# Trunk of an mLSTM layer and an HGRN layer with feed-forward blocks

A Trainium2 kernel in Tile, and a series of changes to it. Each change is traced through the code, then its result is given.

The kernel streams fp32 weights through `raw` tiles, splits each into a high part `wh` and a low part `wl`, and multiplies them with split activations on TensorE into PSUM. The `Side` object steps generators between the main products, so heads, norms and the early preparation of weight squares are traced among the chunks. `prepare_early` loads a square into four `praw` tiles, subtracts blocks in place on VectorE and stores the result in a row of `tscr`; the tiles borrow `yt` tags of `keep` or `p` tags of a layer pool. `claim` closes a group of four `yt` tags and waits until its loan has ended before `slot` writes the head outputs there. Tile derives semaphores and slot waits from the accesses, while `pin` and `late` keep chosen instructions in program order.

## The inputs

The reference program's inputs, by name, type and shape:

~~~text
x: float32 [1, 256, 2048]
norm_mix_g: float32 [2, 2048]
norm_ffn_g: float32 [2, 2048]
mlstm_w_in: float32 [1, 2048, 6176]
mlstm_b_gate: float32 [1, 32]
mlstm_head_g: float32 [1, 2048]
mlstm_w_out: float32 [1, 2048, 2048]
hgrn_w_in: float32 [1, 2048, 10240]
hgrn_lb: float32 [2, 2048]
hgrn_head_g: float32 [1, 2048]
hgrn_w_out: float32 [1, 2048, 2048]
ffn_w_up: float32 [2, 2048, 11008]
ffn_conv_w: float32 [2, 3, 5504]
ffn_conv_b: float32 [2, 5504]
ffn_w_down: float32 [2, 5504, 2048]
final_g: float32 [2048]
~~~

## The kernel

This version passes the check below. Parts that the changes do not touch are left out, as marked.

~~~python
from contextlib import ExitStack
import numpy as np
import concourse.bass as bass
import concourse.tile as tile
from concourse import mybir
F32 = mybir.dt.float32
F32R = mybir.dt.float32r
I32 = mybir.dt.int32
AF = mybir.ActivationFunctionType
ALU = mybir.AluOpType
PSUM = bass.MemoryType.PSUM
P = 128
T = 256
D = 2048
KT = D // P
FT = 5504 // P
FA = 22
FB = FT - FA
AH = 8
BH = 16
EPS = 1e-6
QSCALE = 128 ** -0.5
BIG = 1.0e4
NEG = -3.0e38
_COLS = [
# ... lines 26 to 32 left out
NPP = _n
STEP = 1.9
SPREAD = 2.4
LOOK = 3
RAW = 3
WB = 4
MORE = 2
MIX = 5
LEAD = 48
TEMP = 3
GATES = 4 * AH
SEVEN = (1, 2, 3, 4, 6, 7, 8, 9), (1, 2, 3, 4, 5, 6, 7)
EARLY = 4
END = 3
SCRATCH = 4096
SEVEN_MIX = (2, 4, 6)
QUAD = 32
TMS = (0, 4, 8, 11, 15, 18, 21)
LEVELS = (1, 2, 4, 8, 16, 32, 64)
FINE = 5
C_ID, C_MF, C_MB, C_SUM, C_LV = 0, 128, 384, 640, 768
NCST = C_LV + FINE * QUAD
def trunk_kernel(ctx, tc, xT, x_d, fg_d, pp_d, cst_d, w_gate, w_first, w_aq, w_ak, w_av, w_ao, w_aout, w_ao2,
# ... lines 56 to 58 left out
    keep = ctx.enter_context(tc.tile_pool(name="keep", bufs=1))
    wpool = ctx.enter_context(tc.tile_pool(name="wpool", bufs=1))
    ev = ctx.enter_context(tc.tile_pool(name="ev", bufs=1))
    psm = ctx.enter_context(tc.tile_pool(name="psm", bufs=4, space=PSUM))
    psa = ctx.enter_context(tc.tile_pool(name="psa", bufs=4, space=PSUM))
    pp = keep.tile([P, NPP], F32, name="pp")
    cst = keep.tile([P, NCST], F32, name="cst")
    ones = keep.tile([P, T], F32, name="ones")
    pad = keep.tile([P, 8], F32, name="pad")
    hmx = keep.tile([P, 2], F32, name="mhalf")
    hm = keep.tile([P, 2, D], F32, name="hm")
    ident = cst[:, C_ID:C_ID + P]
    def col(name, i):
        o = OFF[name] + i
        return pp[:, o:o + 1]
    def aux(name):
        return psa.tile([P, 512], F32, tag="aux", name=name)
    class Side:
        def __init__(self):
            self.now, self.jobs = 0.0, []
        def push(self, gen):
            self.jobs.append([gen, self.now])
        def step(self, job):
            try:
                job[1] = self.now + (next(job[0]) or STEP)
            except StopIteration:
                self.jobs.remove(job)
        def tick(self, dt):
            self.now += dt
            for job in list(self.jobs):
                if job[1] <= self.now:
                    self.step(job)
        def until(self, ready):
            while not ready():
                assert self.jobs
                for job in list(self.jobs):
                    self.step(job)
        def drain(self):
            self.until(lambda: not self.jobs)
    side, held = Side(), []
    class Chunk:
        def __init__(self, kind, src, nk, x, done, before=None, last=False, swap=(), first=False, paced=False):
            self.last, self.swap, self.first, self.paced = last, swap, first, paced
            self.kind, self.src, self.nk, self.x, self.done, self.before = kind, src, nk, x, done, before
            self.width = {"fm": 256, "tm": 512, "st": 512}[kind]
    pin = tc.keep_in_program_order
    turns = dict(w=0, t=0, busy=0)
    def load_raw(src, b0, b1, start=nc.sync.dma_start):
        raw = wpool.tile([P, 2048], F32, tag="raw", bufs=RAW, name="raw")
        start(raw[:, :b1 - b0], src[:, b0:b1])
        return raw
    def split_weights(chunks):
        def parts(r, m, pin=lambda ins: ins, more=None):
            where, bufs = wpool, WB
            if more is not None:
                turns["w"] += 1
                if turns["w"] % 3 == 0:
                    where, bufs = more, MORE
            wh, wl = (where.tile([P, 1024], F32R, tag=n, bufs=bufs, name=n) for n in ("wh", "wl"))
            pin(act.copy(wh[:, :m], r))
            turns["low"] = pin(dve.tensor_tensor(wl[:, :m], r, wh[:, :m].bitcast(F32), ALU.subtract)).ins.name
            return wh, wl
        first, loaded = chunks[0], []
        raws = first.load(loaded, chunks[1])
        for k in range(KT):
            if k == 0:
                first.x(0, pin)
            wh, wl = parts(raws[k], 512, pin)
            if k:
                first.x(k, pin)
            yield wh, wl, 1
        for ch in chunks[1:]:
            if ch.kind == "st":
                yield from split_squares(ch, parts)
                continue
            total = ch.nk * ch.width
            for b0 in range(0, total, 2048):
                b1 = min(total, b0 + 2048)
                raw = loaded.pop(0) if loaded else load_raw(ch.src, b0, b1, late if ch.paced else nc.sync.dma_start)
                for c0 in range(0, b1 - b0, 1024):
                    m = min(1024, b1 - b0 - c0)
                    at = b0 + c0 if ch is chunks[1] else total
                    if at == 0:
                        first.gate()
                    if at < LOOK * 1024:
                        wh, wl = parts(raw[:, c0:c0 + m], m, pin)
                    elif ch is chunks[2] and b0 == c0 == 0:
                        wh, wl = parts(raw[:, c0:c0 + m], m, first.behind_v)
                    else:
                        wh, wl = parts(raw[:, c0:c0 + m], m)
                    if at == (LOOK - 1) * 1024:
                        first.sums()
                    yield wh, wl, m // ch.width
    def temporary(pool_, name):
        ff = pool_.name == "ff"
        return pool_.tile([P, 1536], F32, tag="avc" if ff else name, bufs=TEMP if ff else 2, name=name)
    def split_squares(ch, parts):
        units, raws, kept = (ch.nk + 1) // 2, {}, {}
        side.until(lambda: all(ch.waits))
        def raw(u):
            if u not in raws and u < units:
                n = 1536 if u in ch.stored else min(2048, 1024 * ch.nk - 2048 * u)
                raws[u] = load_raw(ch.src, 2048 * u, 2048 * u + n)
# ... lines 162 to 166 left out
        def combine(u):
            r, T = raw(u), temporary(ch.pool, "T")
            B11, B22, B21, B12 = (r[:, j * 512:(j + 1) * 512] for j in range(4))
            T2, T3, T4 = (T[:, j * 512:(j + 1) * 512] for j in range(3))
            for x, y, out in ((B12, B22, T3), (B12, B11, B12), (B22, B12, T2), (B21, T2, T4)):
                dve.tensor_tensor(out, x, y, ALU.subtract)
            kept[u] = T
        for u in range(units):
            r = raw(u)
            yield *parts(r[:, 0:1024], 1024, more=ch.pool), 1
            if u + 1 in ch.seven and u + 1 not in ch.stored:
                combine(u + 1)
            if u in ch.seven:
# ... lines 180 to 184 left out
    def banks():
        return [psm.tile([P, 512], F32, tag="mm", name="mm") for _ in range(2)]
# ... lines 187 to 191 left out
        def product(ps, x, w, stop):
            (xh, xl), (wh, wl) = x, w
            for i, (a, b) in enumerate(((xh, wh), (xh, wl), (xl, wh))):
                pe.matmul(ps, a, b, start=id(ps) not in begun, stop=stop and i == 2)
                begun.add(id(ps))
        def half(x, t):
            return x[:, t * P:(t + 1) * P], x[:, T + t * P:T + (t + 1) * P]
        def block(p, i):
            return tuple(w[:, i * 512:(i + 1) * 512] for w in p)
# ... lines 201 to 234 left out
            def products(*them):
                for ps, x, w in them:
                    product(ps, x, w, u == last and ps in psm_)
                    side.tick(0.65)
            def piece():
                fetch()
                q = ready.pop(0)[:2]
                return block(q, 0), block(q, 1)
# ... lines 243 to 264 left out
    def stream(chunks):
        pieces = split_weights(chunks)
        ready = []
        def fetch():
            p = next(pieces, None)
            if p is not None:
                ready.append(p)
        for _ in range(LOOK):
            fetch()
        for ch in chunks:
# ... lines 275 to 313 left out
            ch.done(ps)
    def split(dst, src, gcol, pin=lambda ins: ins):
        pin(act.activation(dst[:, 0:T], src, AF.Copy, scale=gcol))
        pin(dve.scalar_tensor_tensor(dst[:, T:2 * T], src, gcol, dst[:, 0:T].bitcast(F32), ALU.mult, ALU.subtract))
    def fm_sum(mp, ps, dst):
        b = mp.tile([P, T], F32, tag="b", bufs=3, name="b")
        act.copy(b, ps[:, T:2 * T])
        dve.tensor_tensor(dst, ps[:, 0:T], b, ALU.add)
    def fm_scaled(mp, ps, R, dst, scale=None):
        fm_sum(mp, ps, dst)
        if scale is None:
            dve.tensor_tensor(dst, dst, R, ALU.mult)
        else:
            dve.scalar_tensor_tensor(dst, dst, scale, R, ALU.mult, ALU.mult)
    def late(dst, src):
        tc.keep_in_program_order(nc.sync.dma_start(dst, src))
    class Norm:
        def __init__(self, gname, goff):
            self.g, self.o = gname, goff
            self.xs, self.rc_, self.R_ = [None] * KT, None, None
        def take(self, k, src, g=None, *pin):
            self.xs[k] = keep.tile([P, 2 * T], F32R, tag=f"xt{k}", name=f"xt{k}")
            split(self.xs[k], src, col(self.g, self.o + k) if g is None else g, *pin)
        def squares(self, c, pin=lambda ins: ins):
            if c == 0:
                self.ss = ev.tile([P, 2, 4], F32, tag="ss8", bufs=2, name="ss8")
            cs = slice(512 * c, 512 * c + 512)
            for t in range(2):
                square(hm[:, t, cs], self.ss[:, t, c:c + 1], pin)
        def total(self, pin=lambda ins: ins):
            ss = self.ss
            pin(dve.tensor_tensor(ss[:, :, 0:2], ss[:, :, 0:2], ss[:, :, 2:4], ALU.add))
            pin(dve.tensor_tensor(ss[:, :, 0:1], ss[:, :, 0:1], ss[:, :, 1:2], ALU.add))
        def add(self, c):
            self.squares(c)
            side.push(self.turn(c))
        def turn(self, c):
# ... lines 351 to 353 left out
            for k0 in (4 * c, 4 * c + 2):
                pz = psm.tile([P, 512], F32, tag="mm", name="pz") if held else aux("pz")
# ... lines 356 to 366 left out
        def finish(self):
            sums = [self.ss[:, t, 0:1] for t in range(2)]
            rc = ev.tile([P, 2], F32, tag="rc", bufs=2, name="rc")
            for t in range(2):
                dve.tensor_scalar(rc[:, t:t + 1], sums[t], 1.0 / D, EPS, ALU.mult, ALU.add)
            pool.tensor_tensor(rc, rc, hmx, ALU.pow)
            self.rc_ = rc
        def spread(self):
            dg = ev.tile([P, T], F32, tag="dg", bufs=1, name="dg")
# ... lines 376 to 380 left out
            self.R_ = ev.tile([P, T], F32, tag="R", bufs=2, name="R")
            act.copy(self.R_, pr[:, 0:T])
        @property
        def R(self):
            side.until(lambda: self.R_ is not None)
            return self.R_
        @property
        def rc(self):
            side.until(lambda: self.rc_ is not None)
            return self.rc_
        def x(self, k):
            side.until(lambda: self.xs[k] is not None)
            return self.xs[k]
    class FinalNorm:
        def begin(self, mp):
            small = mp.tile([P, 64], F32, name="fss")
            self.ss = small[:, 0:8].rearrange("p (a b) -> p a b", a=2)
            self.rc = small[:, 8:10]
        def load(self):
            self.g = [keep.tile([P, 512], F32, tag=f"xt{c}", name=f"fg{c}") for c in range(4)]
            for c in range(4):
                pool.dma_start(self.g[c], fg_d[:, c * 512:(c + 1) * 512].broadcast_to([P, 512]))
        def add(self, c):
            cs = slice(512 * c, 512 * c + 512)
            for t in range(2):
                square(hm[:, t, cs], self.ss[:, t, c:c + 1])
            side.push(self.scale(c))
# ... lines 408 to 417 left out
        def half(self, ps, t):
# ... lines 419 to 424 left out
            last = keep.tile([P, 512], F32, tag=f"xt{4 + t}", name="fl")
# ... lines 426 to 435 left out
    def square(src, total, pin=lambda ins: ins):
        jk = ev.tile([P, 512], F32, tag="jk", bufs=1, name="jk")
        pin(act.activation(jk, src, AF.Square, accum_out=total))
    def head_scale(ss, width):
        rs = ev.tile([P, 2], F32, tag="rs", bufs=6, name="rs")
        dve.tensor_scalar(rs, ss, 1.0 / width, EPS, ALU.mult, ALU.add)
        pool.tensor_tensor(rs, rs, hmx, ALU.pow)
        return rs
    def project(wsrc, nk, x, norm):
        def done(c):
            def f_(ps):
                for t in range(2):
                    h = hm[:, t, 512 * c:512 * c + 512]
                    dve.tensor_tensor(h, h, ps[t], ALU.add)
                if norm is not None:
                    norm.add(c)
            return f_
        return [Chunk("tm", wsrc(c), nk, x, done(c)) for c in range(4)]
    def slot(j, name, more=None):
        where = keep if j < KT else more
        return where.tile([P, 2 * T], F32R, tag=f"yt{j}", name=f"{name}{j}")
    def token_sums(mp, i, a, b, S, last=None):
        m = 384 if last else 512
        sx = mp.tile([P, 2 * m], F32R, tag=f"sx{i}", name="sx")
        for i, (x, y, op) in enumerate(((a[:, P:T], b[:, P:T], ALU.add), (a[:, P:T], a[:, 0:P], ALU.subtract),
                                        (S[:, 0:P], a[:, 0:P], ALU.subtract), (b[:, 0:P], S[:, 2 * P:3 * P], ALU.subtract))):
            dve.tensor_tensor(S[:, i * P:(i + 1) * P], x, y, op)
        act.copy(sx[:, 0:m], S[:, 0:m])
        dve.tensor_tensor(sx[:, m:2 * m], S[:, 0:m], sx[:, 0:m].bitcast(F32), ALU.subtract)
        if last:
            act.copy(last[0], S[:, m:512])
            dve.tensor_tensor(last[1], S[:, m:512], last[0].bitcast(F32), ALU.subtract)
        return [(sx[:, i * P:(i + 1) * P], sx[:, m + i * P:m + (i + 1) * P]) for i in range(m // P)] + ([last] if last else [])
    def pair(src, nk, c0, x, sums, norm, seven):
        def part(t, c):
            o = 512 * (c0 + c)
            return hm[:, t, o:o + 512]
        def mid(ps):
            P1, P6, P7, P5 = ps
            u = ev.tile([P, 512], F32, tag="jk", bufs=1, name="u")
# ... lines 476 to 484 left out
        def done(ps):
            for c in range(2):
                for t in range(2):
                    h = part(t, c)
                    dve.tensor_tensor(h, h, ps[2 * t + c], ALU.add)
                if norm is not None and c == 0:
                    norm.add(c0)
            if norm is not None:
                side.push(second())
        def second():
            yield 3.0
            norm.add(c0 + 1)
        ch = Chunk("st", src, nk, x, done)
        ch.mid, ch.seven, ch.sums = mid, seven, sums
        ch.stored, ch.waits, ch.pool, ch.ends, ch.rest = {}, (), None, False, False
        return ch
    order = mybir.DependencyInfo(mybir.DependencyClass.NoSync, mybir.DependencyReason.DATA)
    def behind(ins, name):
        tc.add_manual_dep(ins.ins, name, order, reason="order")
        return ins
    def subtract(blocks, pause, place=lambda ins: ins):
        B11, B22, B21, B12 = blocks
        for x, y, out in ((B12, B22, B22), (B12, B11, B12), (B11, B22, B11), (B21, B11, B21)):
            while turns["busy"]:
                yield 0.6
            place(dve.tensor_tensor(out, x, y, ALU.subtract))
            yield pause
    def prepare(tiles, todo, first, period, finished):
        loaded = []
        def load(i):
            if i < len(todo):
                r = tiles(i)
                for j in range(2):
                    late(r[j], todo[i][0][:, j * 1024:(j + 1) * 1024])
                loaded.append(r)
        yield first
        load(0)
        for i, (_, dst) in enumerate(todo):
            yield period / 2
            load(i + 1)
            yield from subtract([loaded[i][j // 2][:, j % 2 * 512:(j % 2 + 1) * 512] for j in range(4)], period / 24)
            for j in range(2):
                nc.sync.dma_start(dst[:, j * 1024:(j + 1) * 1024], loaded[i][j])
            yield period / 3
        finished.append(True)
    early = ([], []), ([], [])
    lent, closed = set(), set()
    def prepare_early(layer, places):
        todo, finished = early[layer]
        left, running = list(todo), [True] * len(places)
        closed.clear()
        def one(k, place, first, period):
            yield first
            while left and k not in closed:
                lent.add(k)
                src, dst = left.pop(0)
                r = [place(j) for j in range(4)]
                for j in range(4):
                    late(r[j], src[:, j * 512:(j + 1) * 512])
                yield period * 0.6
                yield from subtract(r, 0.6, lambda ins: behind(ins, turns["low"]))
                for j in range(4):
                    nc.sync.dma_start(dst[:, j * 512:(j + 1) * 512], r[j])
                lent.discard(k)
                yield period * 0.4 - 2.4
            running.pop()
            if not running:
                finished.append(True)
        for p in places:
            side.push(one(*p))
    def in_pool(mp, first, period):
        return -1, lambda j: mp.tile([P, 512], F32, tag=f"p{j}", name="praw"), first, period
    def in_slots(k, first, period):
        return k // 4, lambda j: keep.tile([P, 512], F32, tag=f"yt{k + j}", name="praw"), first, period
    def claim(j):
        closed.add(j // 4)
        while j // 4 in lent:
            yield 0.6
    def store(ch, src, u, todo):
        ch.stored[u] = tscr[turns["t"]]
        turns["t"] += 1
        todo.append((src[:, 2048 * u:2048 * (u + 1)], ch.stored[u]))
    def mixed(w, w2, x, norm, close, layer=None):
        c0, _, _, c3 = project(lambda c: w[c // 3], KT, x, norm)
        op, SX, first = ExitStack(), {}, c0.done
        def sums(u):
            side.until(lambda: u in SX)
            return SX[u]
        two = pair(w2, KT, 1, x, sums, norm, SEVEN_MIX)
        if layer is not None:
            for u in SEVEN_MIX:
                store(two, w2, u, early[layer][0])
# ... lines 577 to 585 left out
        def done(ps):
            side.drain()
            close()
            two.pool = op.enter_context(tc.tile_pool(name="op", bufs=1))
            two.pool.tile([P, LEAD], F32, name="lead")
            first(ps)
            side.push(token())
        c0.done, c3.before = done, op.close
        return [c0, two, c3]
    def mlstm(norm, nxt):
        YT = [None] * KT
        H = 64
        stack, startup = ExitStack(), ExitStack()
        sp = startup.enter_context(tc.tile_pool(name="sp", bufs=1))
        gx = sp.tile([P, KT + KT * T], F32, name="gx")
        wg = sp.tile([P, KT * GATES], F32, name="wg")
# ... lines 602 to 604 left out
        def load(loaded, follower):
            raws = [keep.tile([P, 512], F32, tag=f"yt{k}", name=f"raw{k}") for k in range(KT)]
            def w(k):
                pin(nc.sync.dma_start(raws[k], w_first[:, k * 512:(k + 1) * 512]))
            def x(q, a, b):
                q.dma_start(gx[:, a:b], xT[:, a:b])
            x(nc.scalar, 0, KT + T)
            x(nc.scalar, KT + T, KT + 2 * T)
            w(0)
            w(1)
            for k in range(2, KT, 2):
                pin(nc.sync.dma_start(gx[:, KT + k * T:KT + (k + 2) * T], xT[:, KT + k * T:KT + (k + 2) * T]))
                w(k)
                w(k + 1)
            late(wg, w_gate)
            for b in (0, 2048):
                r = wpool.tile([P, 2048], F32, tag="raw", bufs=RAW, name="raw")
                loaded.append(r)
                for c in (0, 1024):
                    late(r[:, c:c + 1024], follower.src[:, b + c:b + c + 1024])
            for c in range(2):
                for t in range(2):
                    late(hm[:, t, c * 1024:(c + 1) * 1024], x_d[t, :, c * 1024:(c + 1) * 1024])
            late(cst[:, 0:C_LV], cst_d[:, 0:C_LV])
            late(pp, pp_d)
            return raws
        def first_x(k, pin=None):
            if pin is not None:
                norm.take(k, hx[:, k], gx[:, k:k + 1], pin)
            return norm.xs[k]
        def begin():
            c = stack.enter_context(tc.tile_pool(name="cols", bufs=1))
            box["cc"] = c.tile([P, 2, H], F32, name="cc")
            box["emn"] = c.tile([P, 2, H], F32, name="emn")
            mp = box["mp"] = stack.enter_context(tc.tile_pool(name="ml", bufs=1))
            box["V"] = [mp.tile([P, 2, 2, 258], F32R, name=name) for name in ("Vh", "Vl")]
            for i, v in enumerate(box["V"]):
                for t in range(2):
                    pool.tensor_copy(v[:, t, :, 256:258], pad[:, 4 * i:4 * i + 4].rearrange("p (a b) -> p a b", a=2))
        def gates(gs):
            with tc.tile_pool(name="gt", bufs=1) as gp:
                R = norm.R
                gz = gp.tile([P, T], F32, name="gz")
# ... lines 648 to 651 left out
                xf = gp.tile([H, T], F32, tag="xf", name="xf")
                e = gp.tile([H, T], F32, name="e")
                u = gp.tile([H, T], F32, tag="u", name="u")
                l = gp.tile([H, T], F32, tag="l", name="l")
                lf = gp.tile([H, T], F32, name="lf")
# ... lines 657 to 666 left out
                B = gp.tile([H, T], F32, tag="l", name="B")
# ... lines 668 to 674 left out
                C = gp.tile([H, T + 2], F32, name="C")
                M = gp.tile([H, T + 2], F32, tag="u", name="M")
                m = gp.tile([H, T], F32, tag="xf", name="m")
# ... lines 678 to 698 left out
        def two_parts(ps, name, scale=None):
            z = box["mp"].tile([P, T], F32, tag="qk", bufs=2, name="qk")
            zs = box["mp"].tile([P, 2 * T], F32R, tag=name, bufs=2, name=name)
            fm_scaled(box["mp"], ps, norm.R, z, scale)
            act.copy(zs[:, 0:T], z)
            dve.tensor_tensor(zs[:, T:2 * T], z, zs[:, 0:T].bitcast(F32), ALU.subtract)
            return zs
        def weights(hd):
            mp, cc = box["mp"], box["cc"]
            Mb = mp.tile([P, 2, T], F32, tag="Mb", bufs=2, name="Mb")
            for dr in range(2):
                r = dr * 32 + hd
                pool.dma_start(Mb[:, dr], mscr[r:r + 1].broadcast_to([P, T]))
            W = mp.tile([P, 768], F32, tag="W", bufs=2, name="W")
            for lo, hi, s, dr, t0, mk in segs:
                cs = cc[:, s, dr * 32 + hd:dr * 32 + hd + 1]
                dve.scalar_tensor_tensor(W[:, lo:hi], Mb[:, dr, t0:t0 + hi - lo], cs, mk, ALU.subtract, ALU.max)
            act.activation(W, W, AF.Exp, scale=-1.0)
            return W
        def head(st, j):
            mp, emn = box["mp"], box["emn"]
            hd = 2 * st["pr"] + j
            turns["busy"] += 1
            q, k, V, W = st["q"][j], st["k"][j], st["V"], st["W"][j]
            S = aux("S")
# ... lines 724 to 728 left out
            Wh = mp.tile([P, 768], F32R, tag="Wh", bufs=2, name="Wh")
            Wl = mp.tile([P, 768], F32R, tag="Wl", bufs=2, name="Wl")
            act.copy(Wh, W)
            dve.tensor_tensor(Wl, W, Wh.bitcast(F32), ALU.subtract)
            yield 3.9
            y = mp.tile([P, 2, T], F32, tag="y", bufs=2, name="y")
            for t, dr, terms in ((0, 0, ((0, 0),)), (0, 1, ((384, 0), (512, 1))),
# ... lines 736 to 738 left out
                for i, (w, v) in enumerate(parts):
                    pe.matmul(pn[:, 0:258], w, v, start=(i == 0), stop=(i == len(parts) - 1))
                rd = mp.tile([P, 1], F32, tag="rd", bufs=4, name="rd")
                act.activation(rd, pn[:, 256:257], AF.Abs)
                dve.tensor_tensor(rd, rd, emn[:, t, dr * 32 + hd:dr * 32 + hd + 1], ALU.max)
                dve.reciprocal(rd, rd)
                if dr == 0:
# ... lines 746 to 749 left out
            ss = mp.tile([P, 2], F32, tag="ss", bufs=2, name="ss")
            for t in range(2):
                jk = ev.tile([P, 512], F32, tag="jk", bufs=1, name="jk")
                act.activation(jk[:, 0:T], y[:, t], AF.Square, accum_out=ss[:, t:t + 1])
            st["y"][j] = (y, head_scale(ss, 256))
            turns["busy"] -= 1
        def finish(st):
            for j in range(2):
                while st["y"][j] is None:
                    yield
                y, rs = st["y"][j]
                yield from claim(2 * (2 * st["pr"] + j))
                turns["busy"] += 1
                pz = aux("pz")
                for t in range(2):
                    dve.scalar_tensor_tensor(y[:, t], y[:, t], rs[:, t:t + 1], st["sg"][:, t, j * T:(j + 1) * T],
                                             ALU.mult, ALU.mult)
                yield
                for t in range(2):
                    for v in range(2):
                        pe.transpose(pz[:, v * T + t * P:v * T + (t + 1) * P], y[:, t, v * P:(v + 1) * P], ident)
                for v in range(2):
                    i = 2 * (2 * st["pr"] + j) + v
                    YT[i] = slot(i, "ya")
                    split(YT[i], pz[:, v * T:(v + 1) * T], col("a_head_g", i))
                turns["busy"] -= 1
                yield
        chunks = []
        for pr in range(AH // 2):
            st = dict(pr=pr, y=[None, None], W=[None, None])
            def done_v(ps, pin=lambda ins: ins, st=st):
                Vh, Vl = box["V"]
                for t in range(2):
                    v, sc = ps[t].rearrange("p (a b) -> p a b", a=2), norm.rc[:, t:t + 1]
                    pin(act.activation(Vh[:, t, :, 0:256], v, AF.Copy, scale=sc))
                    pin(dve.scalar_tensor_tensor(Vl[:, t, :, 0:256], v, sc, Vh[:, t, :, 0:256].bitcast(F32),
                                                 ALU.mult, ALU.subtract))
                st["V"] = (Vh, Vl)
            def done_q(ps, st=st):
                st["q"] = [two_parts(ps[j], "q", QSCALE) for j in range(2)]
                for j in range(2):
                    st["W"][j] = weights(2 * st["pr"] + j)
            def done_k(ps, st=st):
                st["k"] = [two_parts(ps[j], "k") for j in range(2)]
                for j in range(2):
                    side.push(head(st, j))
            def done_o(ps, st=st):
                sg = box["mp"].tile([P, 2, 512], F32, tag="sg", bufs=1, name="sg")
                for t in range(2):
                    act.activation(sg[:, t], ps[t], AF.Sigmoid, scale=norm.rc[:, t:t + 1])
                st["sg"] = sg
                side.push(finish(st))
            def gate():
                pin(dve.tensor_tensor(gw, gw, gx[:, 0:KT].unsqueeze(2).broadcast_to([P, KT, GATES]), ALU.mult))
            def sums():
                for c in range(4):
                    norm.squares(c, pin)
                norm.total(pin)
            def done_first(ps, done_v=done_v):
# ... lines 809 to 812 left out
                gs = ev.tile([P, T], F32, tag="gs", name="gs")
                act.copy(gs, pq[:, 0:T])
                startup.close()
                begin()
                norm.finish()
                done_v(ps, note)
                side.push(start(gs))
                prepare_early(0, (in_slots(12, 38.0, 34.0), in_slots(8, 44.0, 34.0), in_pool(box["mp"], 52.0, 46.0)))
            last = {}
            def note(ins):
                last[ins.ins.engine] = ins.ins.name
                return pin(ins)
            def behind_v(ins):
                behind(ins, last[ins.ins.engine])
                return ins
            def start(gs):
                yield 6.0
                norm.spread()
                yield 1.0
                gates(gs)
            if pr == 0:
                chunks.append(Chunk("tm", w_first, KT, first_x, done_first, first=True))
                chunks[0].load, chunks[0].gate, chunks[0].sums, chunks[0].behind_v = load, gate, sums, behind_v
            else:
                chunks.append(Chunk("tm", w_av[pr - 1], KT, norm.x, done_v, paced=True))
            chunks.append(Chunk("fm", w_aq[pr], KT, norm.x, done_q, swap=((), (2,), (1,), (2,))[pr], paced=pr > 0))
            chunks.append(Chunk("fm", w_ak[pr], KT, norm.x, done_k, paced=pr > 0))
            chunks.append(Chunk("tm", w_ao[pr], KT, norm.x, done_o, paced=pr > 0))
        def yx(k):
            side.until(lambda: YT[k] is not None)
            return YT[k]
        return chunks + mixed(w_aout, w_ao2, yx, nxt, stack.close)
    def hgrn(norm, nxt):
        YT = [None] * KT
        stack = ExitStack()
        box = {}
        def begin():
            mp = box["mp"] = stack.enter_context(tc.tile_pool(name="hg", bufs=1))
            late(cst[:, C_LV:], cst_d[:, C_LV:])
            prepare_early(1, (in_pool(mp, 30.0, 39.0), in_slots(8, 43.0, 42.0), in_slots(4, 56.0, 44.0)))
            box["turn"] = 0
            lb = box["lb"] = mp.tile([P, KT], F32, name="lb")
            oml = box["oml"] = mp.tile([P, KT], F32, name="oml")
            t0 = mp.tile([P, 2, KT], F32, name="t0")
            t1 = mp.tile([P, KT], F32, name="t1")
            raw = pp[:, OFF["lb"]:OFF["lb"] + 2 * KT].rearrange("p (a b) -> p a b", a=2)
            dve.tensor_tensor(t1, raw[:, 0], raw[:, 1], ALU.max)
            for i in range(2):
                dve.tensor_tensor(t0[:, i], raw[:, i], t1, ALU.subtract)
            act.activation(t0, t0, AF.Exp)
            dve.tensor_tensor(t1, t0[:, 0], t0[:, 1], ALU.add)
            dve.reciprocal(t1, t1)
            for i in range(2):
                dve.tensor_tensor(t0[:, i], t0[:, i], t1, ALU.mult)
            dve.tensor_tensor(lb, t0[:, 0], t0[:, 1], ALU.add)
            dve.tensor_tensor(lb, lb, t0[:, 0], ALU.subtract)
            dve.tensor_scalar(oml, lb, -1.0, 1.0, ALU.mult, ALU.add)
        def blocks(z, h):
            return bass.AP(z.tensor, z.offset, [list(z.ap[0]), [640, 2], [2 * h, T // (2 * h)], [T + h, 2], [1, h]])
        def gview(g, n, h):
            return bass.AP(g.tensor, g.offset + 1, [list(g.ap[0]), [n, 2], [2, n // 2], [n - 1, 2], [0, h]])
        def take(hd, what, ps):
            mp = box["mp"]
            st = heads[hd]
            if what == 0:
                st["q"] = mp.tile([P, T], F32, tag="q", bufs=2, name="q")
                fm_scaled(mp, ps, norm.R, st["q"], box["oml"][:, hd:hd + 1])
                st["QK"] = mp.tile([P, 1280], F32, tag="QK", bufs=2, name="QK")
                st["G"] = mp.tile([P, 768], F32, tag="G0", bufs=2, name="G")
# ... lines 882 to 884 left out
            KZ, QZ, G = st["QK"][:, 0:512], st["QK"][:, 640:1152], st["G"]
            z = mp.tile([P, T], F32, tag="z", bufs=2, name="z")
# ... lines 887 to 890 left out
            act.activation(kz, z, AF.Sigmoid, scale=-1.0)
            act.activation(g, g, AF.Identity, bias=lb[:, hd:hd + 1], scale=oml[:, hd:hd + 1])
            pool.tensor_tensor(QZ[:, (1 - dr) * T:(2 - dr) * T], st["q"], g, ALU.mult)
            if dr == 0:
                pool.tensor_copy(G[:, 512:768], g)
            else:
                st["ks"] = mp.tile([P, T], F32, tag="ks", bufs=2, name="ks")
                pool.tensor_tensor(st["ks"], KZ[:, 0:T], KZ[:, T:2 * T], ALU.add)
                side.push(head(hd))
        def head(hd):
            mp = box["mp"]
            st = heads[hd]
            while hd and "done" not in heads[hd - 1]:
                yield 0.3
            QK = st["QK"]
            KZ, QZ = QK[:, 0:640], QK[:, 640:1280]
            q, ks, G = st["q"], st["ks"], st["G"]
            AT = mp.tile([P, 4, P], F32, tag="AT", bufs=2, name="AT")
            AD = mp.tile([P, 2, QUAD], F32, tag="AD", bufs=2, name="AD")
            def gather(h):
                i = box["turn"] % (4 + MIX)
                box["turn"] += 1
                if i < 4:
                    m = keep.tile([P, 2, T], F32, tag=f"yt{KT - 4 + i}", name=f"kq{i}")
                else:
                    m = mp.tile([P, 2, T], F32, tag="kq", bufs=MIX, name="kq")
                act.copy(m, blocks(QK, h))
                return m[:, 0], m[:, 1]
            def product(pd, k, q, n, at):
                for b in range(8):
                    o, c, t = b % 4 * QUAD, b // 4 * pd.shape[1] // 2, at(b)
                    c += t % P if pd.shape[1] == T else 0
                    pe.matmul(pd[o:o + QUAD, c:c + n], k[:, b * QUAD:(b + 1) * QUAD], q[:, t:t + n], start=True, stop=True)
            def both(ps):
                return ps.rearrange("p (a b) -> p a b", a=2)
# ... lines 926 to 930 left out
            for li, h in enumerate(LEVELS):
                two, by = blocks(QK, h), gview(G, n, h)
                for j in range(2):
                    dve.tensor_tensor(two[:, j], two[:, j], by[:, j], ALU.mult)
                if h < 64:
                    ms.append(gather(2 * h))
                    n //= 2
                    G2 = mp.tile([P, 3 * n], F32, tag=f"G{h}", bufs=2, name="G2")
                    pool.tensor_tensor(G2, G[:, 0:6 * n:2], G[:, 1:6 * n:2], ALU.mult)
                    G = G2
# ... lines 941 to 945 left out
            pe.matmul(pa[:, 3 * P:4 * P], KZ[:, T + P:2 * T], QZ[:, 0:P], start=True, stop=True)
            product(pa[:, 0:T], *ms[6], 64, lambda b: (b // 2 ^ 1) * 64)
            product(pa[:, 0:T], *ms[5], QUAD, lambda b: (b ^ 1) * QUAD)
            product(pa[:, 0:T], ks, q, QUAD, lambda b: b * QUAD)
            for i in reversed(range(FINE)):
                product(pd[:, i * 64:(i + 1) * 64], *ms[i], QUAD, lambda b: b * QUAD)
            for j in range(4):
                o = slice(j * QUAD, (j + 1) * QUAD)
# ... lines 954 to 960 left out
            yield
            while "V" not in st["qd"]:
                yield
            V, j = st["qd"]["V"], hd % 4
            py = aux("py")
            y = mp.tile([P, T], F32, tag="y", bufs=4, name="y")
            ss = mp.tile([P, 2], F32, tag="ss", bufs=2, name="ss")
# ... lines 968 to 972 left out
            for t in range(2):
                jk = ev.tile([P, 512], F32, tag="jk", bufs=1, name="jk")
                act.activation(jk[:, 0:P], y[:, t * P:(t + 1) * P], AF.Square, accum_out=ss[:, t:t + 1])
            st["y"] = (y, head_scale(ss, 128))
        def finish(qd, four):
            for j in range(4):
                hd = 4 * qd + j
                while "y" not in heads[hd]:
                    yield
                y, rs = heads[hd]["y"]
                for t in range(2):
                    c = slice(t * P, (t + 1) * P)
                    dve.scalar_tensor_tensor(y[:, c], y[:, c], rs[:, t:t + 1], four["sg"][:, t, j * P:(j + 1) * P],
                                             ALU.mult, ALU.mult)
                yield
                pz = aux("pz")
                for t in range(2):
                    c = slice(t * P, (t + 1) * P)
                    pe.transpose(pz[:, c], y[:, c], ident)
                yield from claim(hd)
                YT[hd] = slot(hd, "yb")
                split(YT[hd], pz[:, 0:T], col("b_head_g", hd))
        heads = [dict() for _ in range(BH)]
        chunks, vs, gs, fs = [], [], [], []
        for qd in range(BH // 4):
            four = dict()
            def done_v(ps, four=four):
                four["V"] = box["mp"].tile([P, 2, 512], F32, tag="V", bufs=1, name="V")
                for t in range(2):
                    act.activation(four["V"][:, t], ps[t], AF.Copy, scale=norm.rc[:, t:t + 1])
            def done_g(ps, four=four, qd=qd):
                sg = four["sg"] = box["mp"].tile([P, 2, 512], F32, tag="sg", bufs=1, name="sg")
                for t in range(2):
                    act.activation(sg[:, t], ps[t], AF.Sigmoid, scale=norm.rc[:, t:t + 1])
                    dve.scalar_tensor_tensor(sg[:, t], ps[t], norm.rc[:, t:t + 1], sg[:, t], ALU.mult, ALU.mult)
                side.push(finish(qd, four))
# ... lines 1009 to 1011 left out
                def done_i(ps, i=i, qd=qd):
                    for f in range(2):
                        r = 2 * i + f
                        take(4 * qd + r // 3, r % 3, ps[f])
# ... lines 1016 to 1025 left out
        def yx(k):
            side.until(lambda: YT[k] is not None)
            return YT[k]
        return chunks + mixed(w_bout, w_bo2, yx, nxt, stack.close, 1)
    def ffn(layer, norm, nxt):
# ... lines 1031 to 1034 left out
        def begin():
            box["mp"] = stack.enter_context(tc.tile_pool(name="ff", bufs=1))
            box["mp"].tile([P, LEAD], F32, name="lead")
            for ch in pairs:
                ch.pool = box["mp"]
            if ending:
                nxt.begin(box["mp"])
# ... lines 1042 to 1067 left out
        for part, (f0, nf) in enumerate(((0, FA), (FA, FB))):
            GT, SX, todo, finished = [], {}, [], []
            def prep(todo=todo, finished=finished, nf=nf):
                if not pairs[0].pool:
                    begin()
                side.push(prepare(lambda i: [box["mp"].tile([P, 1024], F32, tag=("wh", "wl")[i % 2], bufs=MORE, name="praw")
                                             for _ in range(2)],
                                  todo, 18.0, (nf * 10.4 - 26.0) / len(todo), finished))
            for i in range(nf):
                chunks.append(Chunk("fm", w_up[layer, f0 + i], KT, norm.x, done_up(f0 + i, i, GT, SX, SEVEN[part]),
                                    prep if i == 0 else None,
                                    swap=(2,) if part and i == 0 else (3,) if f0 + i == 1 else (), paced=True))
            def two(src, c0, norm, seven, first=0, todo=todo, finished=finished, GT=GT, SX=SX, nf=nf):
                ch = pair(src, nf, c0, lambda k: GT[k], lambda u: SX[u], norm, seven)
                ch.waits = [finished]
                for i, u in enumerate(seven):
                    store(ch, src, u, early[layer][0] if i < first else todo)
                if first:
                    ch.waits = [early[layer][1]] + [finished] * (first < len(seven))
                pairs.append(ch)
                return ch
# ... lines 1089 to 1114 left out
    def swap():
        close0()
        b()
# ... lines 1118 to 1123 left out
def _cols(w, width):
    K, N = w.shape
    v = w.reshape(K // P, P, N // width, width).transpose(2, 1, 0, 3)
    return np.ascontiguousarray(v).reshape(N // width, P, (K // P) * width)
def _pcol(v):
    return np.asarray(v).reshape(-1, P).T
# ... lines 1130 to 1142 left out
def layout(x, norm_mix_g, norm_ffn_g, mlstm_w_in, mlstm_b_gate, mlstm_head_g, mlstm_w_out, hgrn_w_in, hgrn_lb,
           hgrn_head_g, hgrn_w_out, ffn_w_up, ffn_conv_w, ffn_conv_b, ffn_w_down, final_g):
    A = np.asarray
# ... lines 1146 to 1150 left out
    def squares(v):
        m = len(v) // 2
        w = v[:2 * m].reshape(m, 2, P, 2, 512)
        w = np.stack([w[:, 0, :, 0], w[:, 1, :, 1], w[:, 1, :, 0], w[:, 0, :, 1]], axis=2)
        w = w.transpose(1, 0, 2, 3).reshape(P, m * 2048)
        return np.ascontiguousarray(np.concatenate([w, v[2 * m:].transpose(1, 0, 2, 3).reshape(P, -1)], axis=1))
    def outer(w):
        return np.ascontiguousarray(_cols(w, 512)[[0, 3]]), squares(w.reshape(KT, P, 4, 512)[:, :, 1:3])
# ... lines 1159 to 1182 left out
def build(nc, ins, out_shape=(2, P, D), **kw):
    ap = {k: nc.dram_tensor("in_" + k, a.shape, mybir.dt.from_np(a.dtype), kind="ExternalInput").ap()
          for k, a in ins.items()}
    out = nc.dram_tensor("out", out_shape, F32, kind="ExternalOutput").ap()
    mscr = nc.dram_tensor("mscr", (64, T), F32, kind="Internal").ap()
    tscr = nc.dram_tensor("tscr", (len(SEVEN_MIX) + 4 * len(SEVEN[0]) + 4 * len(SEVEN[1]), P, 2048), F32, kind="Internal").ap()
# ... lines 1189 to 1204 left out
~~~

## The check

Each version is built for the chip and then run in the instruction-level simulator with its race detector on. The run must end, and the outputs must be finite and agree with the reference within bounds. A version can fail by a data race (a PSUM bank conflict among them), a semaphore race, a deadlock, NaN or inf, wrong values, a read of memory that it has not written, or a refusal by the build. The simulator fills memory that was never written with NaN and refuses most reads of bytes that still belong to an earlier tile. Tile gives a tile its slot at its first write; tiles of one tag take their slots in the order in which the code first writes them, while other ready work may be reordered; a deadlock over slots is found when the kernel is built.

## Change 1, to the kernel above

~~~diff
--- before.py
+++ after.py
@@ -116,7 +116,7 @@
                     where, bufs = more, MORE
             wh, wl = (where.tile([P, 1024], F32R, tag=n, bufs=bufs, name=n) for n in ("wh", "wl"))
             pin(act.copy(wh[:, :m], r))
-            turns["low"] = pin(dve.tensor_tensor(wl[:, :m], r, wh[:, :m].bitcast(F32), ALU.subtract)).ins.name
+            pin(dve.tensor_tensor(wl[:, :m], r, wh[:, :m].bitcast(F32), ALU.subtract))
             return wh, wl
         first, loaded = chunks[0], []
         raws = first.load(loaded, chunks[1])
@@ -542,7 +542,7 @@
                 for j in range(4):
                     late(r[j], src[:, j * 512:(j + 1) * 512])
                 yield period * 0.6
-                yield from subtract(r, 0.6, lambda ins: behind(ins, turns["low"]))
+                yield from subtract(r, 0.6)
                 for j in range(4):
                     nc.sync.dma_start(dst[:, j * 512:(j + 1) * 512], r[j])
                 lent.discard(k)
~~~

The change stops recording `turns["low"]` in `parts` and drops the edge that placed the subtractions of `prepare_early` behind that instruction, keeping all timings. Two things are to be checked: whether no remaining code reads `turns["low"]`, and whether the unplaced `subtract` instructions on the `praw` tiles can be ordered among the pinned weight splits without a circular wait over slots.

`turns` starts with the keys `w`, `t` and `busy`. The key `low` was written in `parts` and read in the lambda given to `subtract`; the diff removes both lines. `pin` is still applied to the `act.copy` and to the `wl` subtraction, and its return value has no other user there. `behind` keeps its caller `behind_v`, which takes its name from `last`.

The pinned splits are the sixteen of the first chunk and the pieces with `at < LOOK * 1024`, three of `chunks[1]`; for later chunks `at` is `total`, at least 4096. They read raw weights and write `wh` and `wl`. An early subtraction touches only the four `praw` tiles, so neither kind supplies data to the other, and the first chunk's splits, which free the `yt` tags, come earlier in the code. For a slot, its load waits for an earlier tile of its own tag, whose uses are already in the code. `lent` stays set through the four stores and `claim` waits for it before `slot`. Every remaining wait points back to earlier code, so no circle can form, and dropping an edge adds none.

Verdict: it passes the check.

Result: the version passed the check.

## Change 2, to the kernel above

~~~diff
--- before.py
+++ after.py
@@ -507,7 +507,7 @@
         for x, y, out in ((B12, B22, B22), (B12, B11, B12), (B11, B22, B11), (B21, B11, B21)):
             while turns["busy"]:
                 yield 0.6
-            place(dve.tensor_tensor(out, x, y, ALU.subtract))
+            dve.tensor_tensor(out, x, y, ALU.subtract)
             yield pause
     def prepare(tiles, todo, first, period, finished):
         loaded = []
@@ -849,7 +849,7 @@
         def begin():
             mp = box["mp"] = stack.enter_context(tc.tile_pool(name="hg", bufs=1))
             late(cst[:, C_LV:], cst_d[:, C_LV:])
-            prepare_early(1, (in_pool(mp, 30.0, 39.0), in_slots(8, 43.0, 42.0), in_slots(4, 56.0, 44.0)))
+            prepare_early(1, (in_pool(mp, 30.0, 43.0), in_slots(8, 45.0, 50.0), in_slots(4, 60.0, 50.0)))
             box["turn"] = 0
             lb = box["lb"] = mp.tile([P, KT], F32, name="lb")
             oml = box["oml"] = mp.tile([P, KT], F32, name="oml")
~~~

The change makes `subtract` issue its instructions without calling `place`, and lengthens the first delays and periods of `prepare_early` for the second layer, except the pool's first delay. Two things are to be checked: whether data dependencies alone order the `subtract` instructions between the `praw` loads and stores, and whether with the longer periods `claim` still keeps `praw` and `slot` tiles of one `yt` tag apart.

In `prepare_early` the four blocks are the four tiles `r[0]` to `r[3]`. The first subtraction rewrites B22, the second B12, the third reads the new B22 and rewrites B11, and the fourth reads the new B11 and rewrites B21. Each load writes a tile before these, and each store reads it after them. All of these are tracked reads and writes, so load, subtractions and store are ordered by data; `place` added only an edge to an unrelated split. The other caller, `prepare`, passes no `place`.

Layer 1 uses `p0` to `p3`, group 2 (`yt8` to `yt11`) and group 1 (`yt4` to `yt7`). `closed.clear()` reopens the groups when the layer begins. With a period of 50.0 a turn takes 30.0, then four pauses of 0.6, and its stores come before `lent.discard(k)`. `claim(hd)` closes group `hd // 4` and yields until that discard, and only then does `slot(hd, "yb")` follow. Longer turns can lengthen this wait without changing that order. The pool place, key -1, is never closed and takes what remains in `left`.

Verdict: it passes the check.

Result: the version passed the check.

## Change 3, to the kernel above

~~~diff
--- before.py
+++ after.py
@@ -542,7 +542,7 @@
                 for j in range(4):
                     late(r[j], src[:, j * 512:(j + 1) * 512])
                 yield period * 0.6
-                yield from subtract(r, 0.6, lambda ins: behind(ins, turns["low"]))
+                yield from subtract(r, 0.6)
                 for j in range(4):
                     nc.sync.dma_start(dst[:, j * 512:(j + 1) * 512], r[j])
                 lent.discard(k)
~~~

The change calls `subtract` in `prepare_early` with its default `place`, so those subtractions get no manual edge, while `parts` still records `turns["low"]`. Two things are to be checked: whether the tracked dependencies keep each `subtract` between the loads of its `praw` tiles and the stores to `tscr`, and whether the scheduler can place these instructions among the pinned splits without a deadlock over slots.

The default `place` returns its argument, so each subtraction is still issued, only without the edge. `late` writes a `praw`, `subtract` reads and rewrites it, and `nc.sync.dma_start(dst[...], r[j])` reads it: Tile tracks each access. The Trainium skill's DMA page states that only a DMA's full semaphore count means its data has landed, and Tile sets that wait for the subtraction. Each `dst` is its own row, since `store` takes `tscr[turns["t"]]` and adds one. `finished.append(True)` comes after the last place's stores, and `split_squares` waits for `ch.waits` first.

The splits read `raw` or `T` tiles and write `wh` and `wl`; the subtractions touch only `praw` tiles. A subtraction waits for no split's data, whether the split is pinned or not, a split of a square stored in `tscr` comes after that store in the code, and `turns["low"]` is now a name that nobody reads. Within a place the next load of a tag is traced after the previous store. `slot` follows `claim`, which waits for `lent.discard(k)`, after those stores. Each slot is thus handed on in code order, and no wait leads forward to close a circle.

Verdict: it passes the check.

Result: the version passed the check.

## Change 4, on top of change 2

~~~diff
--- before.py
+++ after.py
@@ -849,7 +849,7 @@
         def begin():
             mp = box["mp"] = stack.enter_context(tc.tile_pool(name="hg", bufs=1))
             late(cst[:, C_LV:], cst_d[:, C_LV:])
-            prepare_early(1, (in_pool(mp, 30.0, 43.0), in_slots(8, 45.0, 50.0), in_slots(4, 60.0, 50.0)))
+            prepare_early(1, (in_pool(mp, 30.0, 39.0), in_slots(8, 43.0, 42.0), in_slots(4, 56.0, 44.0)))
             box["turn"] = 0
             lb = box["lb"] = mp.tile([P, KT], F32, name="lb")
             oml = box["oml"] = mp.tile([P, KT], F32, name="oml")
~~~

The change returns the first delays and periods of the second layer's `prepare_early` to their shorter values, while `subtract` continues to ignore `place`. Two things are to be checked: whether at the shorter pace the `praw` tiles in `yt4` to `yt11` are still kept apart from the `slot` tiles by `claim`, and whether the unplaced `subtract` instructions can be scheduled without a circular wait over slots.

Layer 1 lends group 2, `yt8` to `yt11`, from 43.0 with period 42.0, and group 1, `yt4` to `yt7`, from 56.0 with period 44.0. A turn of group 2 loads, waits 25.2, subtracts over four pauses of 0.6, stores and discards its loan, then pauses 14.4. `finish` calls `claim(hd)`, which adds `hd // 4` to `closed` and yields 0.6 while that group is in `lent`. If a turn is open, its stores are traced first; if none is, the loop test ends the place. Either way `slot(hd, "yb")` comes after the last use of every `praw` in its tag, at any pace.

While `finish` waits, its `pz` holds one of the four `aux` slots. The awaited chain is four loads, four VectorE subtractions and four stores on `praw` tiles, and none of them uses `aux`. `subtract` issues without `place`, so these instructions wait only for their loads and for one another. The loads were traced when the loan began, ahead of the `slot` write that waits for the chain. The chain completes and the tag passes on.

Verdict: it passes the check.

Result: the version passed the check.
